# A change to a kernel

A Trainium2 kernel in Tile. Each change is traced through the code before it is run; then its result is given, and at the end why.

## The inputs

From the reference program:

~~~python
D_MODEL = 2048
BATCH = 1
SEQ = 256
DEPTH = 2
N_META = 16
N_A_LAYERS = DEPTH // 2
N_B_LAYERS = DEPTH - N_A_LAYERS
D_RNN = 5 * D_MODEL // 4
N_GATE_BLOCKS = 16
GATE_BLOCK = D_RNN // N_GATE_BLOCKS
CONV_WIDTH = 4
LRU_C = 8.0
HEAD_DIM = 128
N_DIFF_HEADS = D_MODEL // (2 * HEAD_DIM)
QK_WIDTH = 2 * N_DIFF_HEADS * HEAD_DIM
V_WIDTH = N_DIFF_HEADS * 2 * HEAD_DIM
D_FF = 4 * D_MODEL
ROPE_THETA = 10000.0
Q_BLOCK = 128
NORM_EPS = 1e-6
SUBLN_EPS = 1e-5
kernel_name = "yoco_rglru_diffattn_hybrid"
_drawn_inputs = setup_inputs
def setup_inputs(seed: int = 0) -> dict:
    key = jax.random.key(seed)
    ks = jax.random.split(key, 24)
    f32 = jnp.float32
    def nrm(k, shape, fan_in):
        return jax.random.normal(k, shape, f32) * (fan_in ** -0.5)
    def gain(k, shape):
        return 1.0 + 0.05 * jax.random.normal(k, shape, f32)
    u = jax.random.uniform(ks[10], (N_A_LAYERS, D_RNN), f32, minval=0.9, maxval=0.999)
    a0 = u ** (1.0 / LRU_C)
    a_lambda = jnp.log(a0) - jnp.log1p(-a0)
    return {
        "x": jax.random.normal(ks[0], (BATCH, SEQ, D_MODEL), f32),
        "meta_tokens": jax.random.normal(ks[1], (N_META, D_MODEL), f32),
        "a_norm_g": gain(ks[2], (N_A_LAYERS, D_MODEL)),
        "a_w_in": nrm(ks[3], (N_A_LAYERS, D_MODEL, 2 * D_RNN), D_MODEL),
        "a_conv_w": nrm(ks[4], (N_A_LAYERS, CONV_WIDTH, D_RNN), CONV_WIDTH),
        "a_conv_b": 0.02 * jax.random.normal(ks[5], (N_A_LAYERS, D_RNN), f32),
        "a_w_r": nrm(ks[6], (N_A_LAYERS, N_GATE_BLOCKS, GATE_BLOCK, GATE_BLOCK), GATE_BLOCK),
        "a_b_r": 0.02 * jax.random.normal(ks[7], (N_A_LAYERS, D_RNN), f32),
        "a_w_i": nrm(ks[8], (N_A_LAYERS, N_GATE_BLOCKS, GATE_BLOCK, GATE_BLOCK), GATE_BLOCK),
        "a_b_i": 0.02 * jax.random.normal(ks[9], (N_A_LAYERS, D_RNN), f32),
        "a_lambda": a_lambda,
        "a_w_out": nrm(ks[11], (N_A_LAYERS, D_RNN, D_MODEL), D_RNN),
        "kv_norm_g": gain(ks[12], (D_MODEL,)),
        "w_kv": nrm(ks[13], (D_MODEL, QK_WIDTH + V_WIDTH), D_MODEL),
        "b_norm_g": gain(ks[14], (N_B_LAYERS, D_MODEL)),
        "b_w_q": nrm(ks[15], (N_B_LAYERS, D_MODEL, QK_WIDTH), D_MODEL),
        "b_lambda": 0.1 * jax.random.normal(ks[16], (N_B_LAYERS, 4, HEAD_DIM), f32),
        "b_subln_g": gain(ks[17], (N_B_LAYERS, 2 * HEAD_DIM)),
        "b_w_o": nrm(ks[18], (N_B_LAYERS, V_WIDTH, D_MODEL), V_WIDTH),
        "mlp_norm_g": gain(ks[19], (DEPTH, D_MODEL)),
        "mlp_w1": nrm(ks[20], (DEPTH, D_MODEL, D_FF), D_MODEL),
        "mlp_w2": nrm(ks[21], (DEPTH, D_FF, D_MODEL), D_FF),
        "final_norm_g": gain(ks[22], (D_MODEL,)),
    }
def setup_inputs(seed=0):
    import zlib
    import numpy as np
    out = dict(_drawn_inputs(seed))
    spreads = {}
    factors = {'a_b_r': 8.0, 'a_b_i': 8.0, 'kv_norm_g': 2.716, 'b_norm_g': 6.325, 'b_subln_g': 3.041}
    for name, (base, spread) in spreads.items():
        noise = np.random.default_rng([zlib.crc32(name.encode()), seed]).standard_normal(out[name].shape)
        drawn = base * np.exp(spread * noise) if base else spread * noise
        out[name] = __import__('jax').numpy.asarray(drawn.astype(out[name].dtype))
    for name, factor in factors.items():
        out[name] = (out[name] * factor).astype(out[name].dtype)
    return out
~~~

## The kernel

This version passes the check below. Parts that the changes do not touch are left out, as marked.

~~~python
import math
from contextlib import ExitStack
import numpy as np
import concourse.bass as bass
import concourse.tile as tile
from concourse import mybir
from concourse._compat import with_exitstack
from concourse.masks import make_identity
F32 = mybir.dt.float32
F32R = mybir.dt.float32r
AF = mybir.ActivationFunctionType
ALU = mybir.AluOpType
AX = mybir.AxisListType
PSUM = bass.MemoryType.PSUM
P = 128
D = 2048
SEQ = 256
NM = 16
T = NM + SEQ
KT = D // P
DR = 2560
RT = DR // P
FF = 8192
NH = 8
HD = 128
NG = 4
GW = NG * P
EPS = 1e-6
SUB_EPS = 1e-5
LAMBDA_INIT = 0.8 - 0.6 * math.exp(-0.3 * 1)
NEG = -1.0e30
FCH = 8
NF = FF // (FCH * P)
GELU_C = math.sqrt(2.0 / math.pi)
WBUFS = 3
AHEAD = 2
WARM = 9
GO = [0, 0, 1, 2, 3]
GN = [2, 3, 3, 3, 2]
GC = [0, 256, 640, 1024, 1408]
GWIDTH = 1664
@with_exitstack
def trunk(ctx: ExitStack, tc: tile.TileContext, a: dict, out: bass.AP):
    nc = tc.nc
    const = ctx.enter_context(tc.tile_pool(name="const", bufs=1))
    wp = ctx.enter_context(tc.tile_pool(name="wp", bufs=WBUFS))
    up = ctx.enter_context(tc.tile_pool(name="up", bufs=2 * KT))
    gps = ctx.enter_context(tc.tile_pool(name="gps", bufs=5, space=PSUM))
    mps = ctx.enter_context(tc.tile_pool(name="mps", bufs=3, space=PSUM))
    ctx.enter_context(tc.manual_schedule())
    def f32(ap):
        return ap.bitcast(F32)
    def act_tile(name):
        return up.tile([P, 2, T], F32R, tag="u", name=name)
    def acc_tile():
        return gps.tile([P, 512], F32, tag="acc", name="acc")
    def misc_tile():
        return mps.tile([P, 512], F32, tag="misc", name="misc")
    ones = const.tile([P, P], F32, name="ones")
    nc.gpsimd.memset(ones, 1.0)
    ident = const.tile([P, P], F32, name="ident")
    make_identity(nc, ident)
    eps = const.tile([P, 1], F32, name="eps")
    nc.gpsimd.memset(eps, EPS)
    sub_eps = const.tile([P, 1], F32, name="sub_eps")
    nc.gpsimd.memset(sub_eps, SUB_EPS)
    hT = const.tile([P, KT, T], F32, name="hT")
    rs = const.tile([P, T], F32, name="rs")
    ssum = const.tile([P, T], F32, name="ssum")
    cosr = const.tile([P, T], F32, name="cosr")
    sinr = const.tile([P, T], F32, name="sinr")
    sp = const.tile([P, 2, RT], F32, name="sp")
    par = [const.tile([P, P], F32, name=f"par{i}") for i in range(4)]
    stage = []
    where = {}
    rows = [0, 0, 0, 0]
    def param(s, name, src, n, queue=None):
        (queue or nc.gpsimd).dma_start(stage[s][rows[s] : rows[s] + n, :], src.rearrange("(r p) -> r p", p=P))
        where[name] = (s, rows[s])
        rows[s] += n
    def col(name, i=0):
        s, r = where[name]
        return par[s][:, r + i : r + i + 1]
    def cols(name, n, i=0):
        s, r = where[name]
        return par[s][:, r + i : r + i + n]
    def place_params(s):
        yield
        pt = misc_tile()
        nc.tensor.transpose(pt[:, : rows[s]], stage[s][: rows[s], :], ident[: rows[s], : rows[s]])
        yield
        nc.vector.tensor_copy(out=par[s][:, : rows[s]], in_=pt[:, : rows[s]])
# ... lines 93 to 95 left out
    def plan_gemm(w, nk, k_base, n0):
        plan.extend((w, k_base + k0, n0) for k0 in range(0, nk, 4))
    def plan_mlp(layer):
        def first(f):
            for i in range(FCH // NG):
                plan_gemm(w1s[layer], KT, 0, f * FCH * P + i * GW)
        first(0)
        for f in range(NF):
            if f + 1 < NF:
                first(f + 1)
            for i in range(NG):
                plan_gemm(w2s[layer], FCH, f * FCH, i * GW)
    RNN_ORDER = (("x", 0), ("x", 1), ("g", 0), ("x", 2), ("g", 1), ("x", 3), ("g", 2), ("x", 4), ("g", 3), ("g", 4))
# ... lines 109 to 121 left out
    loads, splits, used = [], [], [0]
    def load_next(parts=1):
        if len(loads) == len(plan):
            return
        w, k0, n0 = plan[len(loads)]
        wt = wp.tile([P, 4, GW], F32, tag="w", name="wt")
        for q in range(parts):
            lo, hi = q * 4 // parts, (q + 1) * 4 // parts
            nc.sync.dma_start(
                wt[:, lo:hi, :],
                w[(k0 + lo) * P : (k0 + hi) * P, n0 : n0 + GW].rearrange("(kt p) n -> p kt n", p=P),
            )
        loads.append(wt)
    def split_next():
        h = len(splits)
        if h == 2 * len(plan):
            return
        src = loads[h // 2][:, 2 * (h % 2) : 2 * (h % 2) + 2, :]
        wh = wp.tile([P, 2, GW], F32R, tag="wh", name="wh")
        wl = wp.tile([P, 2, GW], F32R, tag="wl", name="wl")
        nc.scalar.copy(out=wh, in_=src)
        nc.vector.tensor_tensor(out=wl, in0=src, in1=f32(wh), op=ALU.subtract)
        splits.append((wh, wl))
        if h % 2:
            load_next()
    def gemm(w, xs, n, k_base, n0, evac, side=()):
        accs = [acc_tile()[:, :n] for _ in range(NG)]
        nk = len(xs)
        for i in range(nk // 2):
            h = used[0]
            assert plan[h // 2][1:] == (k_base + 4 * (i // 2), n0) and plan[h // 2][0] is w
            while len(splits) < min(h + 1 + AHEAD, 2 * len(plan)):
                split_next()
            wh, wl = splits[h]
            used[0] += 1
            turns()
            for f in side[i] if i < len(side) else ():
                begin(f)
            for j in range(NG):
                for kk in range(2):
                    k = 2 * i + kk
                    o = accs[j]
                    js = slice(j * P, (j + 1) * P)
                    x = xs[k]
                    nc.tensor.matmul(o, lhsT=wh[:, kk, js], rhs=x[:, 0, :n], start=k == 0, stop=False)
                    nc.tensor.matmul(o, lhsT=wh[:, kk, js], rhs=x[:, 1, :n], start=False, stop=False)
                    nc.tensor.matmul(o, lhsT=wl[:, kk, js], rhs=x[:, 0, :n], start=False, stop=k == nk - 1)
            turns()
        evac(accs)
    running = []
    def turns():
        running[:] = [g for g in running if next(g, running) is not running]
    def begin(f):
        g = f()
        if g is not None and next(g, running) is not running:
            running.append(g)
    def do(f, *args):
        return lambda: f(*args)
    def split_into(dsts, srcs, n):
        for dst, src in zip(dsts, srcs):
            nc.scalar.copy(out=dst[:, 0, :n], in_=src)
        for dst, src in zip(dsts, srcs):
            nc.vector.tensor_tensor(out=dst[:, 1, :n], in0=src, in1=f32(dst[:, 0, :n]), op=ALU.subtract)
    def scaled_inputs(ks, g, c0):
        n = T - c0
        us = [act_tile("u") for _ in ks]
        for u, k in zip(us, ks):
            nc.scalar.activation(out=u[:, 0, :n], in_=hT[:, k, c0:], func=AF.Copy, scale=col(g, k))
        for u, k in zip(us, ks):
            nc.vector.scalar_tensor_tensor(
                out=u[:, 1, :n], in0=hT[:, k, c0:], scalar=col(g, k), in1=f32(u[:, 0, :n]),
                op0=ALU.mult, op1=ALU.subtract,
            )
        return us
    def add_squares(pool, ks, c0):
        sqs = []
        for k in ks:
            sq = ssum if k == 0 else pool.tile([P, T], F32, tag="sq", name="sq", bufs=4)
            nc.scalar.activation(out=sq[:, c0:], in_=hT[:, k, c0:], func=AF.Square)
            sqs.append(sq)
        for k, sq in zip(ks, sqs):
            if k:
                nc.gpsimd.tensor_tensor(out=ssum[:, c0:], in0=ssum[:, c0:], in1=sq[:, c0:], op=ALU.add)
    def norm_scale(c0):
        yield
        pt = misc_tile()
        nc.tensor.matmul(pt[:, : T - c0], lhsT=ones, rhs=ssum[:, c0:], start=True, stop=True)
        yield
        nc.scalar.activation(out=rs[:, c0:], in_=pt[:, : T - c0], func=AF.Sqrt, scale=1.0 / D, bias=eps)
        yield
        yield
        nc.vector.reciprocal(out=rs[:, c0:], in_=rs[:, c0:])
    layer_a = ExitStack()
    gp = layer_a.enter_context(tc.tile_pool(name="gp", bufs=1))
    gstage = gp.tile([P, GWIDTH], F32, name="gstage")
    gh = gp.tile([P, GWIDTH], F32R, name="gh")
    gl = gp.tile([P, GWIDTH], F32R, name="gl")
    xps = [gp.tile([P, T + 3], F32, name=f"xp{i}") for i in range(4)]
    def load_gate(g, which):
        src = a[("a_w_r", "a_w_i")[which]][0]
        for b in range(4):
            lo = 160 * b
            while lo < 160 * (b + 1):
                i = lo // P
                hi = min(160 * (b + 1), (i + 1) * P)
                c = GC[i] + 160 * b - P * GO[i]
                nc.sync.dma_start(
                    gstage[lo - i * P : hi - i * P, c : c + 160], src[4 * g + b, lo - 160 * b : hi - 160 * b, :]
                )
                lo = hi
    with ExitStack() as ph:
        def row(name):
            return rp.tile([P, T], F32, tag="row", name=name, bufs=26)
        xr, xs, ge, gs, ys, gate, yt = {}, {}, {}, {}, {}, {}, []
        us = []
        inp = ExitStack()
        xin = inp.enter_context(tc.tile_pool(name="xin", bufs=4))
        tmp = inp.enter_context(tc.tile_pool(name="tmp0", bufs=1))
        stage += [tmp.tile([P, P], F32, name=f"stage{i}") for i in range(4)]
        sq = tmp.tile([P, 2, 4], F32, name="sq")
        nc.gpsimd.memset(gstage, 0.0)
        for xp in xps:
            nc.gpsimd.memset(xp[:, 0:3], 0.0)
        warm = misc_tile()
        for i in range(WARM):
            nc.tensor.matmul(warm[:, :P], lhsT=ones, rhs=ones, start=True, stop=True)
        param(3, "a_norm", a["a_norm_g"][0], KT, queue=nc.sync)
        xm = tmp.tile([NM, D], F32, name="xm")
        nc.sync.dma_start(xm, a["meta_tokens"])
        xts = []
        for c in range(KT // 4):
            cs = slice(c * GW, (c + 1) * GW)
            xt = xin.tile([P, 2, GW], F32, tag="xt", name="xt")
            nc.sync.dma_start(xt, a["x"][0][:, cs].rearrange("(t p) d -> p t d", p=P))
            xts.append(xt)
            if c == 0:
                load_next(parts=2)
        load_next()
        load_next()
        param(1, "conv_w", a["a_conv_w"][0].rearrange("j f -> (j f)"), 4 * RT)
        param(1, "conv_b", a["a_conv_b"][0], RT)
        param(1, "b_r", a["a_b_r"][0], RT)
        param(2, "b_i", a["a_b_i"][0], RT)
        param(2, "lam", a["a_lambda"][0], RT)
        param(0, "kv_norm", a["kv_norm_g"], KT)
        param(0, "b_norm", a["b_norm_g"][0], KT)
        param(0, "mlp0", a["mlp_norm_g"][0], KT)
        param(0, "mlp1", a["mlp_norm_g"][1], KT)
        param(0, "final", a["final_norm_g"], KT)
        param(0, "subln", a["b_subln_g"][0], 2)
        param(0, "b_lambda", a["b_lambda"][0].rearrange("i d -> (i d)"), 4)
        nc.gpsimd.dma_start(cosr, a["rope_cos"])
        nc.gpsimd.dma_start(sinr, a["rope_sin"])
        def turn_in(c, between=None):
            ks = range(4 * c, 4 * c + 4)
            yield
# ... lines 278 to 296 left out
        def token_squares(c):
            for t in range(2):
                junk = tmp.tile([P, GW], F32, tag="junk", name="junk", bufs=2)
                nc.scalar.activation(
                    out=junk, in_=xts[c][:, t, :], func=AF.Square, accum_out=sq[:, t, c : c + 1]
                )
        msq = tmp.tile([P, KT, NM], F32, name="msq")
        ms = tmp.tile([P, NM], F32, name="ms")
        one = tmp.tile([P, 2], F32, name="one")
        diag = tmp.tile([P, 2, P], F32, name="diag")
        def first_scale():
            nc.scalar.activation(out=msq, in_=hT[:, :, 0:NM], func=AF.Square)
            nc.vector.reduce_sum(out=one, in_=sq, axis=AX.X)
            nc.vector.reduce_sum(out=ms, in_=msq.rearrange("p k t -> p t k"), axis=AX.X)
            nc.scalar.activation(out=one, in_=one, func=AF.Sqrt, scale=1.0 / D, bias=eps)
            nc.vector.reciprocal(out=one, in_=one)
            for t in range(2):
                nc.vector.tensor_scalar(
                    out=diag[:, t, :], in0=ident, scalar1=one[:, t : t + 1], scalar2=None, op0=ALU.mult
                )
        def spread_scale():
            yield
            pt = misc_tile()
            nc.tensor.matmul(pt[:, :NM], lhsT=ones, rhs=ms, start=True, stop=False)
            for t in range(2):
                nc.tensor.matmul(
                    pt[:, NM + t * P : NM + (t + 1) * P], lhsT=ones, rhs=diag[:, t, :], start=False, stop=t == 1
                )
            nc.scalar.activation(out=ms, in_=pt[:, :NM], func=AF.Sqrt, scale=1.0 / D, bias=eps)
            nc.vector.tensor_copy(out=rs[:, NM:], in_=pt[:, NM:T])
            nc.vector.reciprocal(out=rs[:, :NM], in_=ms)
        def decay():
            lam = cols("lam", RT)
            lt = [rp.tile([P, RT], F32, name=f"lt{i}", bufs=1) for i in range(4)]
# ... lines 331 to 337 left out
            for m in range(15, 1, -2):
                nc.vector.scalar_tensor_tensor(
                    out=lt[3], in0=lt[3], scalar=1.0 / m, in1=lt[2], op0=ALU.add, op1=ALU.mult
                )
            nc.vector.scalar_tensor_tensor(
                out=lt[3], in0=lt[3], scalar=1.0, in1=lt[1], op0=ALU.add, op1=ALU.mult
            )
            nc.vector.tensor_scalar(out=lt[0], in0=lam, scalar1=-1.0, scalar2=0.0, op0=ALU.mult, op1=ALU.max)
            nc.vector.scalar_tensor_tensor(
                out=lt[3], in0=lt[3], scalar=2.0, in1=lt[0], op0=ALU.mult, op1=ALU.add
            )
            nc.vector.tensor_scalar(out=sp[:, 0, :], in0=lt[3], scalar1=8.0, scalar2=None, op0=ALU.mult)
            nc.vector.tensor_scalar(out=sp[:, 1, :], in0=lt[3], scalar1=-8.0, scalar2=None, op0=ALU.mult)
        def evac_x(accs):
            for xp, acc in zip(xps, accs):
                nc.vector.tensor_tensor(out=xp[:, 3:], in0=acc, in1=rs, op=ALU.mult)
        def conv(base, js):
            for j in js:
                t = base + j
                xr[t] = row("xr")
                nc.scalar.activation(
                    out=xr[t], in_=xps[j][:, 0:T], func=AF.Identity, scale=col("conv_w", t), bias=col("conv_b", t)
                )
            for j in js:
                t = base + j
                for q in range(1, 4):
                    nc.vector.scalar_tensor_tensor(
                        out=xr[t], in0=xps[j][:, q : q + T], scalar=col("conv_w", q * RT + t), in1=xr[t],
                        op0=ALU.mult, op1=ALU.add,
                    )
        def split_x(ts):
            for t in ts:
                xs[t] = rp.tile([P, 2, T], F32R, tag="xs", name="xs", bufs=5)
            split_into([xs[t] for t in ts], [xr[t] for t in ts], T)
        def split_gate():
            nc.scalar.copy(out=gh, in_=gstage)
            nc.gpsimd.tensor_tensor(out=gl, in0=gstage, in1=f32(gh), op=ALU.subtract)
        def gates(g, which):
            yield
            pts = {}
            for j in range(5):
                pts[j] = misc_tile()
                ins = [i for i in range(5) if GO[i] <= j < GO[i] + GN[i]]
                for i in ins:
# ... lines 382 to 393 left out
        def squash(g, which, j, pts):
            s = gate[which, j] = row("gate")
            nc.scalar.activation(
                out=s, in_=pts.pop(j)[:, :T], func=AF.Sigmoid, bias=col(("b_r", "b_i")[which], 5 * g + j)
            )
            if which:
                nc.gpsimd.tensor_tensor(out=s, in0=s, in1=xr.pop(5 * g + j), op=ALU.mult)
        def powers(g, js):
            for j in js:
                t = 5 * g + j
                gate[2, j] = row("a")
                nc.scalar.activation(out=gate[2, j], in_=gate[0, j], func=AF.Exp, scale=sp[:, 1, t : t + 1])
                nc.scalar.activation(out=gate[0, j], in_=gate[0, j], func=AF.Tanh, scale=sp[:, 0, t : t + 1])
        def one_minus_square(js):
            a2 = {}
            for j in js:
                a2[j] = row("a2")
                nc.scalar.activation(out=a2[j], in_=gate[2, j], func=AF.Square)
            for j in js:
                nc.vector.scalar_tensor_tensor(
                    out=gate[0, j], in0=a2[j], scalar=1.0, in1=gate[0, j], op0=ALU.add, op1=ALU.mult
                )
        def roots():
            for j in range(5):
                nc.scalar.activation(out=gate[0, j], in_=gate[0, j], func=AF.Sqrt)
            for j in range(5):
                nc.gpsimd.tensor_tensor(out=gate[1, j], in0=gate[0, j], in1=gate[1, j], op=ALU.mult)
        def scan(g):
            for j in range(5):
                nc.vector.tensor_tensor_scan(
                    out=gate[0, j], data0=gate[2, j], data1=gate[1, j], initial=0.0, op0=ALU.mult, op1=ALU.add
                )
                ys[5 * g + j] = gate[0, j]
        def evac_g(base):
            def evac(accs):
                for j, acc in enumerate(accs):
                    ge[base + j] = row("ge")
                    nc.vector.tensor_tensor(out=ge[base + j], in0=acc, in1=rs, op=ALU.mult)
            return evac
        def gelu_in(base):
            for t in range(base, base + NG):
                gs[t] = row("gs")
                nc.scalar.activation(out=gs[t], in_=ge[t], func=AF.Square)
            for t in range(base, base + NG):
                nc.vector.tensor_scalar(
                    out=gs[t], in0=gs[t], scalar1=0.044715, scalar2=1.0, op0=ALU.mult, op1=ALU.add
                )
            for t in range(base, base + NG):
                nc.gpsimd.tensor_tensor(out=gs[t], in0=gs[t], in1=ge[t], op=ALU.mult)
        def gelu_out(base):
            for t in range(base, base + NG):
                nc.scalar.activation(out=gs[t], in_=gs[t], func=AF.Tanh, scale=GELU_C)
            for t in range(base, base + NG):
                nc.vector.scalar_tensor_tensor(
                    out=ge[t], in0=gs.pop(t), scalar=1.0, in1=ge[t], op0=ALU.add, op1=ALU.mult
                )
        def finish(upto):
            ts = range(len(yt), upto)
            for t in ts:
                nc.vector.scalar_tensor_tensor(
                    out=ge[t], in0=ys.pop(t), scalar=0.5, in1=ge[t], op0=ALU.mult, op1=ALU.mult
                )
            new = [act_tile("y") for _ in ts]
            split_into(new, [ge.pop(t) for t in ts], T)
            yt.extend(new)
        def gemm_x(i, side):
            gemm(w_in, us, T, 0, DR + i * GW, evac_x, side)
        def gemm_g(i, side):
            gemm(w_in, us, T, 0, i * GW, evac_g(NG * i), side)
        for _ in place_params(3):
            pass
        for _ in turn_in(0, split_next):
# ... lines 466 to 469 left out
            def __len__(self):
                return KT
        us = Lazy(us)
        gemm_x(0, [
            [do(turn_in, 1)], [], [do(turn_in, 2), do(token_squares, 0)], [do(token_squares, 1)],
            [do(turn_in, 3), do(token_squares, 2)], [do(token_squares, 3), do(place_params, 1)],
            [do(first_scale), do(place_params, 2)], [do(spread_scale), do(place_params, 0)],
        ])
        turns()
        inp.close()
        load_gate(0, 0)
        rp = ph.enter_context(tc.tile_pool(name="rp", bufs=2))
        A, B = range(0, 2), range(2, 4)
        gemm_x(1, [
            [do(conv, 0, A)], [do(conv, 0, B)], [do(decay)], [do(split_gate)], [do(split_x, range(0, 2))],
            [do(split_x, range(2, 4)), do(load_gate, 0, 1)],
        ])
        for g in range(4):
            lo, hi = 5 * g, 5 * g + 5
            have = NG * (g + 1)
            last = g == 3
            gemm_g(g, [
                [do(scan, g - 1)] if g else [], [do(conv, have, A)], [do(conv, have, B)],
                [do(split_x, range(lo, have))] if g else [], [do(split_x, range(have, hi)), do(gates, g, 0)], [],
                [do(split_gate)] + ([] if last else [do(load_gate, g + 1, 0)]),
                [do(finish, have - 4)] if g else [],
            ])
            (gemm_g if last else gemm_x)(g + 1 if last else g + 2, [
                [do(gelu_in, NG * g), do(gates, g, 1)], [], [do(gelu_out, NG * g)],
                [do(powers, g, range(0, 2))], [do(powers, g, range(2, 4))],
                [do(powers, g, range(4, 5)), do(one_minus_square, range(0, 3))],
                [do(one_minus_square, range(3, 5))] + ([] if last else [do(split_gate), do(load_gate, g + 1, 1)]),
                [do(roots)],
            ])
        us = Lazy()
        def evac_h(base):
            def evac(accs):
                ks = range(base, base + NG)
                for k, acc in zip(ks, accs):
                    nc.vector.tensor_tensor(out=hT[:, k, :], in0=hT[:, k, :], in1=acc, op=ALU.add)
                us.extend(scaled_inputs(ks, "mlp0", 0))
                add_squares(rp, ks, 0)
            return evac
        yl = yt
        class LazyY:
            def __len__(self):
                return RT
            def __getitem__(self, i):
                return yl[i]
        for i in range(NG):
            gemm(w_out, LazyY(), T, 0, i * GW, evac_h(NG * i), [
                [do(scan, 3), do(gelu_in, 16)], [do(finish, 14)], [do(gelu_out, 16)], [do(finish, 16)],
                [do(finish, 18)], [do(finish, RT)],
            ] if i == 0 else ())
    layer_a.close()
    def mlp(layer, c0, us, evac_last):
        n = T - c0
        w1, w2 = w1s[layer], w2s[layer]
        with tc.tile_pool(name=f"mp{layer}", bufs=NG) as mp:
            def first(f):
                hid = []
                def evac(accs):
                    zs = [mp.tile([P, T], F32, tag="z", name="z")[:, :n] for _ in accs]
                    qs = [mp.tile([P, T], F32, tag="q", name="q")[:, :n] for _ in accs]
                    for z, acc in zip(zs, accs):
                        nc.vector.tensor_tensor(out=z, in0=acc, in1=rs[:, c0:], op=ALU.mult)
                    for z, q in zip(zs, qs):
                        nc.vector.scalar_tensor_tensor(out=q, in0=z, scalar=0.0, in1=z, op0=ALU.max, op1=ALU.mult)
                    hs = [act_tile("hid") for _ in accs]
                    split_into(hs, qs, n)
                    hid.extend(hs)
                for i in range(FCH // NG):
                    side = [[], [], [do(norm_scale, c0)]] if f == 0 and i == 0 else ()
                    gemm(w1, us, n, 0, f * FCH * P + i * GW, evac, side)
                return hid
            def second(f, hid):
                for i in range(NG):
                    def evac(accs):
                        ks = range(NG * i, NG * (i + 1))
                        for k, acc in zip(ks, accs):
                            h = hT[:, k, c0:]
                            nc.vector.tensor_tensor(out=h, in0=h, in1=acc, op=ALU.add)
                        if f == NF - 1:
                            evac_last(mp, ks)
                    gemm(w2, hid, n, f * FCH, i * GW, evac)
            pending = first(0)
            for f in range(NF):
                hid = pending
                if f + 1 < NF:
                    pending = first(f + 1)
                second(f, hid)
    uq = []
    def after_mlp0(mp, ks):
        uq.extend(scaled_inputs(ks, "b_norm", 0))
        add_squares(mp, ks, 0)
    mlp(0, 0, us, after_mlp0)
    with ExitStack() as ph:
        ap_ = ph.enter_context(tc.tile_pool(name="ap", bufs=2))
        identr = ap_.tile([P, P], F32R, name="identr", bufs=1)
        mask = ap_.tile([P, 2, 2, P], F32R, name="mask", bufs=1)
        msrc = ap_.tile([P, 2, P], F32, name="msrc", bufs=1)
        lp = ap_.tile([P, 2], F32, name="lp", bufs=1)
        nlam = ap_.tile([P, 1], F32, name="nlam", bufs=1)
        sg = ap_.tile([P, 2], F32, name="sg", bufs=1)
        def prepare():
            nc.gpsimd.memset(msrc, 0.0)
            nc.gpsimd.affine_select(
                out=msrc[:, 1, :], in_=msrc[:, 1, :], pattern=[[-1, P]], compare_op=ALU.is_ge, fill=NEG,
                base=0, channel_multiplier=1,
            )
            nc.vector.tensor_copy(out=identr, in_=ident)
            for b in range(2):
                nc.vector.tensor_copy(out=mask[:, 0, b, :], in_=msrc[:, 1, :])
                nc.vector.tensor_copy(out=mask[:, 1, b, :], in_=msrc[:, b, :])
            lv = cols("b_lambda", 4).rearrange("p (i j) -> p i j", j=2)
            nc.vector.tensor_tensor(out=lp, in0=lv[:, :, 0], in1=lv[:, :, 1], op=ALU.mult)
            yield
            pt = misc_tile()
            nc.tensor.matmul(pt[:, :2], lhsT=ones, rhs=lp, start=True, stop=True)
            yield
            nc.scalar.activation(out=lp, in_=pt[:, :2], func=AF.Exp)
            nc.vector.scalar_tensor_tensor(
                out=nlam, in0=lp[:, 1:2], scalar=-LAMBDA_INIT, in1=lp[:, 0:1], op0=ALU.add, op1=ALU.subtract
            )
            nc.vector.tensor_scalar(
                out=sg, in0=cols("subln", 2), scalar1=1.0 - LAMBDA_INIT, scalar2=None, op0=ALU.mult
            )
        def scale_rope():
            yield from norm_scale(0)
            nc.vector.tensor_tensor(out=cosr, in0=cosr, in1=rs, op=ALU.mult)
            nc.vector.tensor_tensor(out=sinr, in0=sinr, in1=rs, op=ALU.mult)
        def rope(dsts, accs, c0):
            n = T - c0
            t1s = [ap_.tile([P, T], F32, tag="rt", name="rt", bufs=4)[:, :n] for _ in accs]
            for dst, acc, t1 in zip(dsts, accs, t1s):
                nc.scalar.copy(out=t1[0:64], in_=acc[64:128])
                nc.scalar.copy(out=t1[64:128], in_=acc[0:64])
                nc.vector.tensor_tensor(out=dst, in0=acc, in1=cosr[:, c0:], op=ALU.mult)
            for dst, t1 in zip(dsts, t1s):
                nc.vector.tensor_tensor(out=t1, in0=t1, in1=sinr[:, c0:], op=ALU.mult)
                nc.gpsimd.tensor_tensor(out=dst, in0=dst, in1=t1, op=ALU.add)
        qt, uk = {}, Lazy()
        for i in range(NG):
            def evac_q(accs):
                qs = [ap_.tile([P, SEQ], F32, tag="q", name="q", bufs=KT) for _ in accs]
                rope(qs, accs, NM)
                for j, q in enumerate(qs):
                    qt[NG * i + j] = q
            def more_uk(i=i):
                uk.extend(scaled_inputs(range(NG * i, NG * (i + 1)), "kv_norm", 0))
            side = [[], [], [scale_rope] if i == 0 else [], [more_uk], [], [prepare] if i == 1 else []]
            gemm(w_q, [u[:, :, NM:] for u in uq], SEQ, 0, i * GW, evac_q, side)
        def scores(h, kt, b, st):
            e = NM + (b + 1) * P
            scale = 1.0 / math.sqrt(HD)
            sm = ap_.tile([P, 4], F32, tag="sm", name="sm", bufs=4)
# ... lines 626 to 648 left out
            for c in range(2):
                p = ap_.tile([P, T], F32, tag="p", name="p", bufs=6)
# ... lines 651 to 656 left out
        def blend(h, b, st):
            e = NM + (b + 1) * P
            pr, sm = st[h, b]
            nc.vector.reciprocal(out=sm[:, 2:4], in_=sm[:, 2:4])
            nc.vector.tensor_tensor(out=sm[:, 3:4], in0=sm[:, 3:4], in1=nlam, op=ALU.mult)
            nc.scalar.activation(out=pr[0][:, :e], in_=pr[0][:, :e], func=AF.Copy, scale=sm[:, 2:3])
            nc.vector.scalar_tensor_tensor(
                out=pr[0][:, :e], in0=pr[1][:, :e], scalar=sm[:, 3:4], in1=pr[0][:, :e],
                op0=ALU.mult, op1=ALU.add,
            )
        def turn(h, b, st, at):
            if b == 0:
                at[h] = (
                    ap_.tile([NM, SEQ], F32, tag="atm", name="atm"),
                    ap_.tile([P, SEQ], F32, tag="at0", name="at0"),
                    ap_.tile([P, P], F32, tag="at1", name="at1"),
# ... lines 673 to 684 left out
            if b:
                nc.scalar.copy(out=at[h][2], in_=tp[:, 2 * P : 3 * P])
        def place_v(j, vt, vs3):
            yield
            tp = misc_tile()
            nc.tensor.transpose(tp[:NM, 0:P], vt[j][:, 0:NM], ident)
            nc.tensor.transpose(tp[:, P : 2 * P], vt[j][:, NM : NM + P], ident)
            nc.tensor.transpose(tp[:, 2 * P : 3 * P], vt[j][:, NM + P : T], ident)
            yield
            js = slice(j * P, (j + 1) * P)
            nc.scalar.copy(out=vs3[0][:, js], in_=tp[:NM, 0:P])
            nc.scalar.copy(out=vs3[1][:, js], in_=tp[:, P : 2 * P])
            nc.vector.tensor_copy(out=vs3[2][:, js], in_=tp[:, 2 * P : 3 * P])
        def weigh(h, at, vs3, st):
# ... lines 699 to 702 left out
            for v in range(2):
                c = 2 * (h % 2) + v
                vs = slice(c * P, (c + 1) * P)
                nc.tensor.matmul(po[:, v, :], lhsT=vm[:, vs], rhs=atm, start=v == 0, stop=False)
                nc.tensor.matmul(po[:, v, :], lhsT=v0[:, vs], rhs=at0, start=False, stop=False)
                nc.tensor.matmul(po[:, v, P:], lhsT=v1[:, vs], rhs=at1, start=False, stop=v == 1)
            yield
            sq = ap_.tile([P, 2, SEQ], F32, tag="osq", name="osq")
            nc.scalar.activation(out=sq, in_=po, func=AF.Square)
            nc.vector.tensor_tensor(out=sq[:, 0, :], in0=sq[:, 0, :], in1=sq[:, 1, :], op=ALU.add)
            st[h] = po, sq
        def sub_norm(h, st):
            yield
            po, sq = st[h]
            ss = misc_tile()
            nc.tensor.matmul(ss[:, :SEQ], lhsT=ones, rhs=sq[:, 0, :], start=True, stop=True)
            yield
            ro = ap_.tile([P, SEQ], F32, tag="ro", name="ro")
            nc.scalar.activation(out=ro, in_=ss[:, :SEQ], func=AF.Sqrt, scale=1.0 / (2 * HD), bias=sub_eps)
            yield
            yield
            nc.vector.reciprocal(out=ro, in_=ro)
            ofs = []
            for v in range(2):
                of = ap_.tile([P, SEQ], F32, tag="of", name="of")
                nc.vector.scalar_tensor_tensor(
                    out=of, in0=po[:, v, :], scalar=sg[:, v : v + 1], in1=ro, op0=ALU.mult, op1=ALU.mult
                )
                ofs.append(of)
            os_ = [act_tile("o") for v in range(2)]
            split_into(os_, ofs, SEQ)
            ot.extend(os_)
        ot = Lazy()
        after_v = ()
        for pair in range(NH // 2):
            kt, vt, st, at = {}, {}, {}, {}
            def evac_k(accs):
                ks = [ap_.tile([P, T], F32, tag="k", name="k", bufs=6) for _ in accs]
                rope(ks, accs, 0)
                for j, k in enumerate(ks):
                    kt[NG * pair + j] = k
            def evac_v(accs):
                for j, acc in enumerate(accs):
                    vt[j] = ap_.tile([P, T], F32, tag="vt", name="vt", bufs=4)
                    nc.vector.tensor_tensor(out=vt[j], in0=acc, in1=rs, op=ALU.mult)
            gemm(w_kv, uk, T, 0, pair * GW, evac_k, after_v)
            h0, h1 = 2 * pair, 2 * pair + 1
            def B(h, b):
                return do(blend, h, b, st)
            def S(h, b):
                return do(scores, h, kt, b, st)
            def R(h, b):
                return do(turn, h, b, st, at)
            gemm(w_kv, uk, T, 0, D + pair * GW, evac_v, [
                [], [S(h0, 0)], [S(h0, 1)], [B(h0, 0), S(h1, 0)], [B(h0, 1), R(h0, 0), S(h1, 1)],
                [B(h1, 0), R(h0, 1)], [B(h1, 1), R(h1, 0)], [R(h1, 1)],
            ])
            vs3 = (
                ap_.tile([NM, GW], F32, tag="vm", name="vm", bufs=1),
                ap_.tile([P, GW], F32, tag="v0", name="v0", bufs=1),
                ap_.tile([P, GW], F32, tag="v1", name="v1", bufs=1),
            )
            after_v = [
                [do(place_v, 0, vt, vs3), do(place_v, 1, vt, vs3)], [do(place_v, 2, vt, vs3), do(place_v, 3, vt, vs3)],
                [do(weigh, h0, at, vs3, st)], [do(weigh, h1, at, vs3, st), do(sub_norm, h0, st)],
                [do(sub_norm, h1, st)],
            ]
        us = Lazy()
        for i in range(NG):
            def evac_o(accs):
                ks = range(NG * i, NG * (i + 1))
                for k, acc in zip(ks, accs):
                    h = hT[:, k, NM:]
                    nc.vector.tensor_tensor(out=h, in0=h, in1=acc, op=ALU.add)
                us.extend(scaled_inputs(ks, "mlp1", NM))
                add_squares(ap_, ks, NM)
            gemm(w_o, ot, SEQ, 0, i * GW, evac_o, after_v if i == 0 else ())
    with tc.tile_pool(name="fp", bufs=1) as fp:
        osb = fp.tile([P, 2, D], F32, name="osb")
        def after_mlp1(mp, ks):
            fs = []
            for k in ks:
                f = mp.tile([P, T], F32, tag="z", name="f")
                nc.scalar.activation(out=f[:, :SEQ], in_=hT[:, k, NM:], func=AF.Copy, scale=col("final", k))
                fs.append(f)
            add_squares(mp, ks, NM)
            if ks[-1] < KT - 1:
                begin(do(turn_out, ks, fs))
            else:
                for _ in turn_out(ks, fs):
                    pass
        def turn_out(ks, fs):
            yield
            yield
            for k, f in zip(ks, fs):
                tp = misc_tile()
                for t in range(2):
                    nc.tensor.transpose(tp[:, t * P : (t + 1) * P], f[:, t * P : (t + 1) * P], ident)
                nc.vector.tensor_copy(
                    out=osb[:, :, k * P : (k + 1) * P], in_=tp[:, : 2 * P].rearrange("p (t q) -> p t q", t=2)
                )
        mlp(1, NM, us, after_mlp1)
        rt = fp.tile([P, 2], F32, name="rt")
        pt = misc_tile()
        for t in range(2):
            nc.tensor.matmul(
                pt[:, 2 * t : 2 * t + 2], lhsT=ssum[:, NM + t * P : NM + (t + 1) * P], rhs=ones[:, 0:2],
                start=True, stop=True,
            )
        nc.scalar.activation(
            out=rt, in_=pt[:, 0:4].rearrange("p (t i) -> p t i", i=2)[:, :, 0], func=AF.Sqrt,
            scale=1.0 / D, bias=eps,
        )
        nc.vector.reciprocal(out=rt, in_=rt)
        for c in range(2):
            for t in range(2):
                cs = slice(c * D // 2, (c + 1) * D // 2)
                if t == 0:
                    nc.vector.tensor_scalar_mul(osb[:, t, cs], osb[:, t, cs], rt[:, t : t + 1])
                else:
                    nc.scalar.activation(out=osb[:, t, cs], in_=osb[:, t, cs], func=AF.Copy, scale=rt[:, t : t + 1])
                nc.sync.dma_start(out[0][t * P : (t + 1) * P, cs], osb[:, t, cs])
def _rope_tables():
    freq = np.arange(0, HD, 2, dtype=np.float32) / np.float32(HD)
    inv = (np.float32(1.0) / (np.float32(10000.0) ** freq)).astype(np.float32)
    ang = inv[:, None] * np.arange(T, dtype=np.float32)[None, :]
    cos, sin = np.cos(ang).astype(np.float32), np.sin(ang).astype(np.float32)
    return np.concatenate([cos, cos]), np.concatenate([-sin, sin])
_INS = [
# ... lines 832 to 835 left out
def kernel(**inputs):
# ... lines 837 to 842 left out
    for name, v in given.items():
        arrays[f"in_{name}"] = v
        args[name] = nc.dram_tensor(f"in_{name}", v.shape, mybir.dt.from_np(v.dtype), kind="ExternalInput").ap()
    out = nc.dram_tensor("out_0", (1, SEQ, D), F32, kind="ExternalOutput").ap()
# ... lines 847 to 851 left out
~~~

## The check

Each version is built for the chip and then run in the instruction-level simulator with its race detector on. The run must end, and the outputs must be finite and agree with the reference within bounds. A version can fail by a data race, a semaphore race, a deadlock, NaN or inf, wrong values, a read of memory that it has not written, or a refusal by the build. The simulator fills memory that was never written with NaN and refuses most reads of bytes that still belong to an earlier tile. Tile gives a tile its slot at its first write; tiles of one tag take their slots in the order in which the code first writes them, while other ready work may be reordered; a deadlock over slots is found when the kernel is built. The race detector takes semaphore waits and drains, with what follows from them, as order. Queue order serves between TensorE's matmuls and transposes, except in the row-tile case below; on another engine it does not order a compute instruction's write after an earlier compute instruction's read, whatever the distance. It also counts as data races, when nothing orders them, two engines on one PSUM bank and 32-partition quadrant, reads included; two matmuls from different row tiles of one tiling mode into one bank and quadrant; and two Pool instructions in which different Q7 cores both read or both write the same 16 partitions, the cores being counted from each operand's start partition. A wait on an engine's compute instruction covers its earlier compute instructions. Most reads of SBUF or PSUM bytes last written under another tensor's name are refused, padding included.

## Change 1, to the kernel above

~~~diff
--- before.py
+++ after.py
@@ -150,13 +150,15 @@
         for i in range(nk // 2):
             h = used[0]
             assert plan[h // 2][1:] == (k_base + 4 * (i // 2), n0) and plan[h // 2][0] is w
+            while len(splits) <= h:
+                split_next()
+            turns()
+            for f in side[i] if i < len(side) else ():
+                begin(f)
             while len(splits) < min(h + 1 + AHEAD, 2 * len(plan)):
                 split_next()
             wh, wl = splits[h]
             used[0] += 1
-            turns()
-            for f in side[i] if i < len(side) else ():
-                begin(f)
             for j in range(NG):
                 for kk in range(2):
                     k = 2 * i + kk
@@ -196,7 +198,7 @@
     def add_squares(pool, ks, c0):
         sqs = []
         for k in ks:
-            sq = ssum if k == 0 else pool.tile([P, T], F32, tag="sq", name="sq", bufs=4)
+            sq = ssum if k == 0 else pool.tile([P, T], F32, tag="sq", name="sq", bufs=3)
             nc.scalar.activation(out=sq[:, c0:], in_=hT[:, k, c0:], func=AF.Square)
             sqs.append(sq)
         for k, sq in zip(ks, sqs):
@@ -231,7 +233,7 @@
                 lo = hi
     with ExitStack() as ph:
         def row(name):
-            return rp.tile([P, T], F32, tag="row", name=name, bufs=26)
+            return rp.tile([P, T], F32, tag="row", name=name, bufs=27)
         xr, xs, ge, gs, ys, gate, yt = {}, {}, {}, {}, {}, {}, []
         us = []
         inp = ExitStack()
@@ -254,10 +256,8 @@
             xt = xin.tile([P, 2, GW], F32, tag="xt", name="xt")
             nc.sync.dma_start(xt, a["x"][0][:, cs].rearrange("(t p) d -> p t d", p=P))
             xts.append(xt)
-            if c == 0:
-                load_next(parts=2)
-        load_next()
-        load_next()
+            if c < 3:
+                load_next(parts=2 if c == 0 else 1)
         param(1, "conv_w", a["a_conv_w"][0].rearrange("j f -> (j f)"), 4 * RT)
         param(1, "conv_b", a["a_conv_b"][0], RT)
         param(1, "b_r", a["a_b_r"][0], RT)
@@ -352,19 +352,26 @@
             for xp, acc in zip(xps, accs):
                 nc.vector.tensor_tensor(out=xp[:, 3:], in0=acc, in1=rs, op=ALU.mult)
         def conv(base, js):
+            taps = {}
             for j in js:
                 t = base + j
                 xr[t] = row("xr")
                 nc.scalar.activation(
                     out=xr[t], in_=xps[j][:, 0:T], func=AF.Identity, scale=col("conv_w", t), bias=col("conv_b", t)
                 )
-            for j in js:
-                t = base + j
-                for q in range(1, 4):
+                taps[j] = row("tap")
+                nc.scalar.activation(
+                    out=taps[j], in_=xps[j][:, 1 : 1 + T], func=AF.Copy, scale=col("conv_w", RT + t)
+                )
+            for q in range(2, 4):
+                for j in js:
+                    t = base + j
                     nc.vector.scalar_tensor_tensor(
                         out=xr[t], in0=xps[j][:, q : q + T], scalar=col("conv_w", q * RT + t), in1=xr[t],
                         op0=ALU.mult, op1=ALU.add,
                     )
+            for j in js:
+                nc.gpsimd.tensor_tensor(out=xr[base + j], in0=xr[base + j], in1=taps[j], op=ALU.add)
         def split_x(ts):
             for t in ts:
                 xs[t] = rp.tile([P, 2, T], F32R, tag="xs", name="xs", bufs=5)
@@ -408,7 +415,7 @@
             a2 = {}
             for j in js:
                 a2[j] = row("a2")
-                nc.scalar.activation(out=a2[j], in_=gate[2, j], func=AF.Square)
+                nc.gpsimd.tensor_tensor(out=a2[j], in0=gate[2, j], in1=gate[2, j], op=ALU.mult)
             for j in js:
                 nc.vector.scalar_tensor_tensor(
                     out=gate[0, j], in0=a2[j], scalar=1.0, in1=gate[0, j], op0=ALU.add, op1=ALU.mult
@@ -489,17 +496,18 @@
             have = NG * (g + 1)
             last = g == 3
             gemm_g(g, [
-                [do(scan, g - 1)] if g else [], [do(conv, have, A)], [do(conv, have, B)],
-                [do(split_x, range(lo, have))] if g else [], [do(split_x, range(have, hi)), do(gates, g, 0)], [],
+                [do(conv, have, A)], [do(scan, g - 1)] if g else [], [do(conv, have, B)],
+                [do(split_x, range(lo, have))] if g else [], [do(split_x, range(have, hi)), do(gates, g, 0)],
+                [do(finish, have - 6)] if g else [],
                 [do(split_gate)] + ([] if last else [do(load_gate, g + 1, 0)]),
                 [do(finish, have - 4)] if g else [],
             ])
             (gemm_g if last else gemm_x)(g + 1 if last else g + 2, [
                 [do(gelu_in, NG * g), do(gates, g, 1)], [], [do(gelu_out, NG * g)],
                 [do(powers, g, range(0, 2))], [do(powers, g, range(2, 4))],
-                [do(powers, g, range(4, 5)), do(one_minus_square, range(0, 3))],
-                [do(one_minus_square, range(3, 5))] + ([] if last else [do(split_gate), do(load_gate, g + 1, 1)]),
-                [do(roots)],
+                [do(powers, g, range(4, 5)), do(one_minus_square, range(0, 4))],
+                [] if last else [do(split_gate), do(load_gate, g + 1, 1)],
+                [do(one_minus_square, range(4, 5)), do(roots)],
             ])
         us = Lazy()
         def evac_h(base):
@@ -518,7 +526,7 @@
                 return yl[i]
         for i in range(NG):
             gemm(w_out, LazyY(), T, 0, i * GW, evac_h(NG * i), [
-                [do(scan, 3), do(gelu_in, 16)], [do(finish, 14)], [do(gelu_out, 16)], [do(finish, 16)],
+                [do(scan, 3)], [do(gelu_in, 16), do(finish, 14)], [do(finish, 16)], [do(gelu_out, 16)],
                 [do(finish, 18)], [do(finish, RT)],
             ] if i == 0 else ())
     layer_a.close()
@@ -584,6 +592,8 @@
             lv = cols("b_lambda", 4).rearrange("p (i j) -> p i j", j=2)
             nc.vector.tensor_tensor(out=lp, in0=lv[:, :, 0], in1=lv[:, :, 1], op=ALU.mult)
             yield
+            yield
+            yield
             pt = misc_tile()
             nc.tensor.matmul(pt[:, :2], lhsT=ones, rhs=lp, start=True, stop=True)
             yield
@@ -715,13 +725,29 @@
             yield
             po, sq = st[h]
             ss = misc_tile()
-            nc.tensor.matmul(ss[:, :SEQ], lhsT=ones, rhs=sq[:, 0, :], start=True, stop=True)
-            yield
-            ro = ap_.tile([P, SEQ], F32, tag="ro", name="ro")
-            nc.scalar.activation(out=ro, in_=ss[:, :SEQ], func=AF.Sqrt, scale=1.0 / (2 * HD), bias=sub_eps)
-            yield
-            yield
+            for b in range(2):
+                nc.tensor.matmul(
+                    ss[:, 2 * b : 2 * b + 2], lhsT=sq[:, 0, b * P : (b + 1) * P], rhs=ones[:, 0:2],
+                    start=b == 0, stop=b == 1,
+                )
+            yield
+            ro = ap_.tile([P, 2], F32, tag="ro", name="ro")
+            diag = ap_.tile([P, 2, P], F32, tag="diag", name="diag")
+            nc.scalar.activation(
+                out=ro, in_=ss[:, 0:4].rearrange("p (b i) -> p b i", i=2)[:, :, 0], func=AF.Sqrt,
+                scale=1.0 / (2 * HD), bias=sub_eps,
+            )
             nc.vector.reciprocal(out=ro, in_=ro)
+            for b in range(2):
+                nc.vector.tensor_scalar(
+                    out=diag[:, b, :], in0=ident, scalar1=ro[:, b : b + 1], scalar2=None, op0=ALU.mult
+                )
+            yield
+            spread = misc_tile()[:, :SEQ]
+            nc.tensor.matmul(spread, lhsT=ones, rhs=diag.rearrange("p b q -> p (b q)"), start=True, stop=True)
+            yield
+            ro = ap_.tile([P, SEQ], F32, tag="rof", name="rof")
+            nc.scalar.copy(out=ro, in_=spread)
             ofs = []
             for v in range(2):
                 of = ap_.tile([P, SEQ], F32, tag="of", name="of")
@@ -754,8 +780,8 @@
             def R(h, b):
                 return do(turn, h, b, st, at)
             gemm(w_kv, uk, T, 0, D + pair * GW, evac_v, [
-                [], [S(h0, 0)], [S(h0, 1)], [B(h0, 0), S(h1, 0)], [B(h0, 1), R(h0, 0), S(h1, 1)],
-                [B(h1, 0), R(h0, 1)], [B(h1, 1), R(h1, 0)], [R(h1, 1)],
+                [], [], [S(h0, 0)], [S(h0, 1)], [B(h0, 0), S(h1, 0)], [B(h0, 1), R(h0, 0), S(h1, 1)],
+                [B(h1, 0), R(h0, 1)], [B(h1, 1), R(h1, 0)],
             ])
             vs3 = (
                 ap_.tile([NM, GW], F32, tag="vm", name="vm", bufs=1),
@@ -763,7 +789,7 @@
                 ap_.tile([P, GW], F32, tag="v1", name="v1", bufs=1),
             )
             after_v = [
-                [do(place_v, 0, vt, vs3), do(place_v, 1, vt, vs3)], [do(place_v, 2, vt, vs3), do(place_v, 3, vt, vs3)],
+                [R(h1, 1), do(place_v, 0, vt, vs3), do(place_v, 1, vt, vs3)], [do(place_v, 2, vt, vs3), do(place_v, 3, vt, vs3)],
                 [do(weigh, h0, at, vs3, st)], [do(weigh, h1, at, vs3, st), do(sub_norm, h0, st)],
                 [do(sub_norm, h1, st)],
             ]
@@ -779,36 +805,53 @@
             gemm(w_o, ot, SEQ, 0, i * GW, evac_o, after_v if i == 0 else ())
     with tc.tile_pool(name="fp", bufs=1) as fp:
         osb = fp.tile([P, 2, D], F32, name="osb")
+        last_sq = []
         def after_mlp1(mp, ks):
+            last = ks[-1] == KT - 1
             fs = []
             for k in ks:
+                if last:
+                    sq = mp.tile([P, T], F32, tag="lsq", name="lsq")
+                    nc.scalar.activation(out=sq[:, NM:], in_=hT[:, k, NM:], func=AF.Square)
+                    last_sq.append(sq)
                 f = mp.tile([P, T], F32, tag="z", name="f")
                 nc.scalar.activation(out=f[:, :SEQ], in_=hT[:, k, NM:], func=AF.Copy, scale=col("final", k))
                 fs.append(f)
-            add_squares(mp, ks, NM)
             if ks[-1] < KT - 1:
+                add_squares(mp, ks, NM)
                 begin(do(turn_out, ks, fs))
             else:
-                for _ in turn_out(ks, fs):
-                    pass
+                last_fs.extend(fs)
+        last_fs = []
         def turn_out(ks, fs):
             yield
             yield
-            for k, f in zip(ks, fs):
-                tp = misc_tile()
+            tps = []
+            for i, f in enumerate(fs):
+                if i % 2 == 0:
+                    tps.append(misc_tile())
                 for t in range(2):
-                    nc.tensor.transpose(tp[:, t * P : (t + 1) * P], f[:, t * P : (t + 1) * P], ident)
+                    o = (2 * t + i % 2) * P
+                    nc.tensor.transpose(tps[-1][:, o : o + P], f[:, t * P : (t + 1) * P], ident)
+            yield
+            for i, tp in enumerate(tps):
+                k = ks[2 * i]
                 nc.vector.tensor_copy(
-                    out=osb[:, :, k * P : (k + 1) * P], in_=tp[:, : 2 * P].rearrange("p (t q) -> p t q", t=2)
+                    out=osb[:, :, k * P : (k + 2) * P], in_=tp.rearrange("p (t q) -> p t q", t=2)
                 )
         mlp(1, NM, us, after_mlp1)
         rt = fp.tile([P, 2], F32, name="rt")
         pt = misc_tile()
+        parts = [ssum] + last_sq
         for t in range(2):
-            nc.tensor.matmul(
-                pt[:, 2 * t : 2 * t + 2], lhsT=ssum[:, NM + t * P : NM + (t + 1) * P], rhs=ones[:, 0:2],
-                start=True, stop=True,
-            )
+            ts = slice(NM + t * P, NM + (t + 1) * P)
+            for i, part in enumerate(parts):
+                nc.tensor.matmul(
+                    pt[:, 2 * t : 2 * t + 2], lhsT=part[:, ts], rhs=ones[:, 0:2],
+                    start=t == 0 and i == 0, stop=t == 1 and i == len(parts) - 1,
+                )
+        for _ in turn_out(range(KT - NG, KT), last_fs):
+            pass
         nc.scalar.activation(
             out=rt, in_=pt[:, 0:4].rearrange("p (t i) -> p t i", i=2)[:, :, 0], func=AF.Sqrt,
             scale=1.0 / D, bias=eps,
~~~

### Trace

1. Hunks, in order:
- `gemm`: side work is issued before the look-ahead splits (tags `wh`, `wl`).
- `add_squares`: `sq` goes from 4 to 3 slots.
- `row`: 26 to 27 slots.
- The three first weight loads are interleaved with `xt`.
- `conv`: tap 1 goes to a new `row("tap")` on ScalarE and is added on GpSimd.
- `a2` is squared on GpSimd.
- The side lists of layer A and `w_out` are reordered.
- `prepare`: two more yields.
- `sub_norm`: column sums into `ss[:, 0:4]`; new `ro`, `diag`, `spread` (tag `misc`) and `rof`.
- The attention side list shifts by one step; `R(h1, 1)` moves to `after_v[0]`.
- Final part: new tag `lsq` in `mp`; `turn_out` packs two tiles per bank; the last `turn_out` and the sums run after `mlp(1, ...)`.

2. `gemm`. Does split h exist when needed? `while len(splits) <= h` makes it. Split h+2 takes the slot of h-1, whose matmuls were issued in the previous step. The loads are still three, against `WBUFS = 3`.

3. `sq` with 3 slots. For ks 4..7 the fourth Square needs the slot of the first. That slot is freed by the GpSimd add into `ssum`, which needs only the first Square and earlier adds. No cycle forms.

4. Live `row` count.
- After `gemm_x(2)`: xr5-7, 15 gates and ge0-3 make 22.
- `gemm_g(1)`: `conv A` adds two `xr` and two taps, 26, then 24. `scan` frees 10, giving 14. `conv B` gives 16, `gates` 21, `finish(2)` 17, `finish(4)` 13, and `evac_g` 17.
- Next gemm: `gs` 21, a transient 22 in `squash`, 17, `powers` 22, four `a2` 26, back to 22.
- g=2 and g=3 repeat these numbers. After `gemm_g(4)` the four `ge` give 26, and `scan(3)` drops it to 16.

The peak is 26 of 27.

5. Data order in layer A.
- `conv` at step 0 reads `xps` written by the preceding `evac_x`. All four taps are summed: 0, then 2 and 3, then 1. The GpSimd operands are SBUF tiles starting at partition 0.
- `finish(have - 6)` for g=3 covers t=8,9, with `ys` from `scan(1)` and `ge` from `gelu_out(8)`.
- In `w_out`, 12 `yt` exist at the start. `finish(16)` needs ys15 (step 0) and ge12-15 (done in `gemm_g(4)`). `gelu_out(16)` at step 3 precedes `finish(18)` at step 4. `yt[19]` is first read at step 9.

6. `sub_norm` values. `ss[p, 2b]` is the sum over features for token bP+p. Only b=0 has `start`. The Trainium skill's page "PSUM — Partial Sum Buffer" states that such a matmul clears the written-bits of the whole bank on the quadrants it writes, and that a later matmul on clear bits overwrites. So columns 2:4 are overwritten correctly. `ones.T @ diag` puts `ro[q, b]` in column bP+q on every partition, N=256. The `of` instruction has a single PSUM input, `po`.

7. `misc` slots in `sub_norm`. The allocation of `po` is left out. If `po` is `misc`, the end of step 4 holds po(h0), po(h1) and spread(h0), and ss(h1) is a fourth. It waits for `nc.scalar.copy(out=ro, in_=spread)`, issued in the first `turns()` of step 5, ahead of that step's splits. That copy needs only the `spread` matmul, which precedes ss(h1), so this is a stall and not a cycle. `ot` for h1 is extended at the start of step 6, and `w_o` reads `ot[12]` at step 6 and `ot[14]` at step 7.

8. `R(h1, 1)` binds `st` and `at` at `do(...)`. It starts at step 0 and `weigh(h1)` starts at step 3. With two `place_v` it makes three `misc` tiles. The middle of `turn` is left out.

9. SBUF bytes per partition.
- Fixed pools: const 25,056, `wp` 49,152 and `up` 69,632 make 143,840.
- Layer A is unchanged, with +1,088 for `row` and -1,088 for `sq`. It totals about 212,192.
- The printed tags of `ap_` total 66,784, a net +1,024, giving 210,624, below the layer A figure.
- Final phase: `osb` 16,384 plus `mp` 16,320, far below.

10. `turn_out` layout. The offset is `(2t + i%2)*P`, so columns 0:256 hold t=0 for k and k+1, and columns 256:512 hold t=1. This matches `"p (t q) -> p t q"` into `osb[:, :, k*P:(k+2)*P]`. For ks up to 11 the three yields end within the 8 turns of the next gemm, inside `mp`.

11. Final sums. `ssum` holds k=0..11 and `last_sq` holds 12..15. One `start` at t=0, i=0 is followed by accumulation, and t=1 overwrites on clear bits as in step 6. `pt` and two `tps` fill the 3 `misc` slots exactly. The arithmetic is right.

12. Lifetime of `last_sq` and `last_fs`. Both come from `mp.tile(...)`, tags `lsq` and `z`. `mp` is opened by `with tc.tile_pool(name=f"mp{layer}", bufs=NG) as mp:` inside `mlp`, and that block ends when `mlp(1, NM, us, after_mlp1)` returns. Is every read of these tiles inside the block?
- Before the change the last group ran `for _ in turn_out(ks, fs): pass` inside `after_mlp1`, and the later sums read only `ssum` from `const`.
- After the change, `lhsT=part[:, ts]` with `part` from `last_sq` is traced after the return.
- The eight transposes of `turn_out(range(KT - NG, KT), last_fs)` are traced after it too.

So 16 TensorE instructions read eight tiles whose pool has been closed. No line keeps `mp` open or moves these tiles into `fp`.

13. What could follow at run time? After `mp` closes, the only new SBUF tile is `rt`, in `fp`, which was open before `mp`. Nothing printed overwrites those bytes, and each was written under its own name: `sq[:, NM:]` covers columns 16:272, and `f[:, :SEQ]` covers 0:256. Wrong values or a stale read are therefore not shown. The fault is a use of tiles outside their pool's scope, met while the kernel is traced. The Trainium skill does not say how such a use is treated.

14. Weighing. Values, PSUM flags, `row` slots and space close in steps 4 to 11. The over-subscribed slots of steps 3 and 7 resolve across engines, and a deadlock there is only a lesser possibility. The access to closed-pool tiles in step 12 occurs on every schedule and before any simulation. The forecast is a refusal by the build. Should the closed pool be tolerated, step 13 points to a pass.

Verdict before the run: the build refuses it (chance of passing: 36 in 100).

### Result

The version passed the check.

## Why change 1 passed

A near version deadlocked:

~~~text
DeadlockException: Deadlock detected!
Tile gs_3840 (needed by I-3841, InstActivation from kernel.py::443) is waiting for a slot of tag 'row' of pool 'rp' (bufs=26); all of that tag's slots are held by a_3642, a_3645, a_3678, a_3681, a_3712, gate_2587, gate_2599, gate_2608, gate_3328, gate_3330, gate_3332, gate_3344, gate_3353, gate_3544, gate_3547, gate_3550, gate_3563, gate_3573, ge_3461, ge_3463, ge_3465, ge_3467, ge_3828, ge_3830, ge_3832, ge_3834.
Tile wt_3901 (needed by I-3902, InstDMACopy from kernel.py::130) is waiting for a slot of tag 'w' of pool 'wp' (bufs=3); all of that tag's slots are held by wt_3652, wt_3731, wt_3802.
[cut]
~~~

From that version to this one:

~~~diff
--- before.py
+++ after.py
@@ -199,5 +199,5 @@
         sqs = []
         for k in ks:
-            sq = ssum if k == 0 else pool.tile([P, T], F32, tag="sq", name="sq", bufs=4)
+            sq = ssum if k == 0 else pool.tile([P, T], F32, tag="sq", name="sq", bufs=3)
             nc.scalar.activation(out=sq[:, c0:], in_=hT[:, k, c0:], func=AF.Square)
             sqs.append(sq)
@@ -234,5 +234,5 @@
     with ExitStack() as ph:
         def row(name):
-            return rp.tile([P, T], F32, tag="row", name=name, bufs=26)
+            return rp.tile([P, T], F32, tag="row", name=name, bufs=27)
         xr, xs, ge, gs, ys, gate, yt = {}, {}, {}, {}, {}, {}, []
         us = []
@@ -527,5 +527,5 @@
         for i in range(NG):
             gemm(w_out, LazyY(), T, 0, i * GW, evac_h(NG * i), [
-                [do(gelu_in, 16), do(finish, 14)], [do(scan, 3)], [do(gelu_out, 16)], [do(finish, 16)],
+                [do(scan, 3)], [do(gelu_in, 16), do(finish, 14)], [do(finish, 16)], [do(gelu_out, 16)],
                 [do(finish, 18)], [do(finish, RT)],
             ] if i == 0 else ())
~~~

The tightest place is tag `row` of pool `rp` at the entry to the `w_out` gemm. After `gemm_g(4)` the live rows are 15 gates and `a` tiles, ge12-15, and the four `ge` from its evacuation. ys12-14 are also live, since `finish(12)` consumed ys10 and ys11; that makes 26.

The near version's message lists exactly 26 holders: five `a_`, thirteen `gate_` and eight `ge_`. It issued `do(gelu_in, 16)` first, so `gs_3840` needed a 27th slot. The holders are freed only by `scan(3)` and `finish`, which come later in the manually scheduled code. The rule is in the message: a tile waits for a slot of its tag, and here none was freed ahead of it.

The passing list opens with `[do(scan, 3)]`. That releases five `a` and five `gate[1, j]` tiles, leaving 16, and `gelu_in(16)` then brings the count to 20. `bufs=27` alone would give one slot where `gelu_in` holds four `gs` until `gelu_out` (not run), so the reorder is what keeps it right. The deadlock was found at build, so no program resulted.

The reads of `last_sq` and `last_fs` after `mp` closes were accepted by the build. The only later SBUF tile is `rt` in `fp`, and each column read was written under its own name.

On a chip. No chip run of this version is shown, and a pass in the simulator leaves that open.

The trace in hindsight. Step 14 went wrong: "The forecast is a refusal by the build." It rested on step 12, which found reads of `lsq` and `z` tiles after `mp` closes. Step 13 then admitted "The Trainium skill does not say how such a use is treated." A refusal was assumed with no printed rule behind it.

The printed code and the check pointed the other way. The check refuses most reads of bytes that are unwritten or were last written under another name. Step 13 had already shown that neither applies, since `rt` is the only later SBUF tile, and `sq[:, NM:]` and `f[:, :SEQ]` cover what is read. The run showed that the build accepts these reads.

Step 4's count holds: 26 live rows before `scan(3)`, the same 26 holders that the near version's message lists. Step 7's timing holds too: `sub_norm` for h1 begins at step 4 and has four yields, so `ot` is extended in the first `turns()` of step 6. Step 13's "The fault is a use of tiles outside their pool's scope" is false: the check reported no fault there.

To carry over. When side work that allocates from a full tag is reordered, count the live tiles at each step and check that the releasing work (here `scan`) is written before the next allocation, or can run without waiting for it. A read of a tile after its pool's `with` block ends is no ground by itself to forecast a refusal; check whether a later tile can take those bytes.
